# A change to a kernel

A Trainium2 kernel in raw Bass. Each change is traced through the code before it is run; then its result is given, and at the end why.

## The inputs

From the reference program:

~~~python
D_MODEL = 2048
BATCH = 1
SEQ = 256
DEPTH = 2
CHUNK = 64
EPS = 1e-6
N_BRANCH = 3
BRANCH_WIDTH = D_MODEL // 2
S5_WIDTH = BRANCH_WIDTH
S5_GROUP = 16
S5_GROUPS = S5_WIDTH // S5_GROUP
S5_STATE = 64
S5_BLOCK = 128
SSD_INNER = BRANCH_WIDTH
SSD_HEAD_DIM = 64
SSD_HEADS = SSD_INNER // SSD_HEAD_DIM
SSD_GROUPS = 2
SSD_STATE = 128
SSD_CONV = 4
SSD_CONV_DIM = SSD_INNER + 2 * SSD_GROUPS * SSD_STATE
ATT_HEAD_DIM = 64
ATT_HEADS = BRANCH_WIDTH // ATT_HEAD_DIM
ATT_KV_HEADS = 4
ATT_REP = ATT_HEADS // ATT_KV_HEADS
ATT_WIDTH = ATT_HEADS * ATT_HEAD_DIM
ATT_KV_WIDTH = ATT_KV_HEADS * ATT_HEAD_DIM
WINDOW = 128
WINDOW_CHUNKS = WINDOW // CHUNK
ROT_DIM = ATT_HEAD_DIM // 4
ROPE_THETA = 500000.0
IN_SIZES = (S5_WIDTH, S5_WIDTH, SSD_INNER, SSD_CONV_DIM, SSD_HEADS,
            ATT_WIDTH, ATT_KV_WIDTH, ATT_KV_WIDTH, ATT_WIDTH, N_BRANCH * D_MODEL)
D_IN = sum(IN_SIZES)
kernel_name = "hybrid_s5_ssd_swa_gated_trunk"
~~~

The reference program's inputs, by name, type and shape:

~~~text
x: float32 [1, 256, 2048]
norm_w: float32 [2, 2048]
w_in: float32 [2, 2048, 13328]
s5_a_re: float32 [2, 64, 64]
s5_a_im: float32 [2, 64, 64]
s5_b_re: float32 [2, 64, 64, 16]
s5_b_im: float32 [2, 64, 64, 16]
s5_c_re: float32 [2, 64, 16, 64]
s5_c_im: float32 [2, 64, 16, 64]
s5_d: float32 [2, 1024]
s5_log_dt: float32 [2, 64]
s5_w_glu: float32 [2, 1024, 1024]
s5_b_glu: float32 [2, 1024]
ssd_conv_w: float32 [2, 4, 1536]
ssd_conv_b: float32 [2, 1536]
ssd_dt_bias: float32 [2, 16]
ssd_a_log: float32 [2, 16]
ssd_d: float32 [2, 16]
ssd_norm_w: float32 [2, 1024]
att_q_norm: float32 [2, 64]
att_k_norm: float32 [2, 64]
att_sinks: float32 [2, 16]
w_branch: float32 [2, 3, 1024, 2048]
w_out: float32 [2, 2048, 2048]
~~~

## The kernel

This version passes the check below. Parts that the changes do not touch are left out, as marked.

~~~python
import math
from contextlib import ExitStack
import numpy as np
import concourse.bass as bass
from concourse import mybir
F32 = mybir.dt.float32
F32R = mybir.dt.float32r
ALU = mybir.AluOpType
ACT = mybir.ActivationFunctionType
AX = mybir.AxisListType
P = 128
D_MODEL, TOK, DEPTH = 2048, 256, 2
KT = D_MODEL // P
# ... lines 14 to 16 left out
LAG = 4
CH = TOK // LAG
ST = S5_GROUPS * S5_STATE // P
HEADS, KV_HEADS, HD = 16, 4, 64
CONV = 4
EPS = 1e-6
PAIR = 2048
WIDE = 512
QUAD = PAIR // WIDE
N_GROUP = 12
# ... lines 27 to 32 stand in the diff
PP = {}
# ... lines 34 to 39 left out
NPP = _at
# ... lines 41 to 47 stand in the diff
TWO_PI = 6.2831850
# ... lines 49 to 54 left out
def constants():
    c = np.zeros((P, NCC), np.float32)
    k = np.arange(P)
    def put(name, a):
        at, w = CC[name]
        c[:, at:at + w] = np.asarray(a, np.float32).reshape(P, w)
# ... lines 61 to 66 left out
    half = HD // 8
# ... lines 68 to 81 left out
    cos, sin = np.ones((P, TOK)), np.zeros((P, TOK))
    for h in (0, HD):
        for i in range(half):
            for r in (h + i, h + half + i):
                cos[r], sin[r] = np.cos(ang[:, i]), np.sin(ang[:, i])
    put("cos", cos)
# ... lines 88 to 93 stand in the diff
class Steps:
    def __init__(self, sem, names):
        self.sem, self.names, self.seen = sem, names, []
    def mark(self, ins, name):
        self.seen.append(name)
        ins.then_inc(self.sem, 1)
        return ins
# ... lines 101 to 105 left out
def program(nc, x, norm_w, params, consts, bdense, stream, xs_out, order):
    with ExitStack() as ctx:
        def sem(name):
            return ctx.enter_context(nc.semaphore(name))
# ... lines 110 to 113 left out
        def sb(name, shape, dt=F32):
            n = 4
            for d in shape[1:]:
                n *= d
            o = top[0]
            top[0] += (n + 31) // 32 * 32
            return at(name, shape, dt, o)
        o_raw = top[0]
# ... lines 122 to 129 stand in the diff
        cst = sb("cst", [P, NCC])
        par = sb("par", [P, NPP])
        nw = sb("nw", [P, DEPTH + 1, KT])
        kt = sb("kt", [P, 2, TOK])
        vt = sb("vt", [P, 2, TOK])
        rstd = sb("rstd", [P, TOK])
# ... lines 136 to 141 left out
# ... lines 142 to 147 stand in the diff
        prod2 = at("prod2", [P, 2, TOK], F32, o_proj + (SG + 4) * TOK * 4)
        state = at("state", [P, 2, 4, CH], F32, o_proj + (SG + 6) * TOK * 4)
        xc = sb("xc", [P, TOK])
        o_tt = top[0]
        tt = sb("tt", [P, TOK])
# ... lines 153 to 159 stand in the diff
        qh = sb("qh", [P, TOK])
        rq = sb("rq", [P, TOK])
# ... lines 162 to 171 stand in the diff
        ut = sb("ut", [P, 4, CH])
# ... lines 173 to 181 left out
        t5 = sb("t5", [P, TOK])
# ... lines 183 to 185 left out
        def al(name, shape, dt=F32):
            n = 4
            for d in shape[1:]:
                n *= d
            o = w0[0]
            w0[0] += (n + 31) // 32 * 32
            assert w0[0] <= nc.sbuf_usable_end
# ... lines 193 to 200 stand in the diff
        sv = al("sv", [P, 2, TOK])
        csr = al("csr", [P, TOK])
        w0[0] = work
        x_old = al("x_old", [P, KT, TOK])
# ... lines 205 to 208 left out
        ssq = al("ssq", [P, 2, 2 * TOK])
# ... lines 210 to 215 left out
        mm = ctx.enter_context(nc.psum_tensor("mm", [P, 2, 512], F32))
        bs = ctx.enter_context(nc.psum_tensor("bs", [P, 512], F32))
        by = ctx.enter_context(nc.psum_tensor("by", [P, 512], F32))
        b4 = ctx.enter_context(nc.psum_tensor("b4", [P, 512], F32))
        b5 = ctx.enter_context(nc.psum_tensor("b5", [P, 512], F32))
        b6 = ctx.enter_context(nc.psum_tensor("b6", [P, 512], F32))
# ... lines 222 to 224 left out
        ps_att = by[:, 256:512]
# ... lines 226 to 230 left out
        landed = [sem(f"landed{i}") for i in range(RAW)]
        hi_done = sem("hi_done")
# ... lines 233 to 238 stand in the diff
        branch_sum = sem("branch_sum")
# ... lines 240 to 244 left out
        par_in = sem("par_in")
# ... lines 246 to 255 left out
        x_new = sem("x_new")
# ... lines 257 to 267 left out
                s = Steps(sem({"P": "pe", "V": "vec", "A": "act", "G": "pool"}[e] + {"L": "_layer", "M": "_mix", "S": "_s5"}[kind]),
                          None if order is None else order[kind + e])
                steps[kind + e] = s
        LP, LV, LA, LG = (steps["L" + e] for e in "PVAG")
        MP, MV, MA, MG = (steps["M" + e] for e in "PVAG")
        SP, SV, SA, SGp = (steps["S" + e] for e in "PVAG")
        def C(name, w=None):
            a, n = CC[name]
            return cst[:, a:a + (w or n)]
        def PR(name, a=0, n=1):
            o = PP[name][0] + a
            return par[:, o:o + n]
# ... lines 280 to 282 left out
            def layer(self, L):
                for s in (LP, LV, LA, LG):
                    self.b[s] = self.e.snap((L + 2) * s.n)
# ... lines 286 to 294 left out
            def wait(self, s, name, back=0):
                self.e.wait_ge(s.sem, self.b[s] + (s.place(name) - back * s.n))
            def settle(self):
                self.e.sem_inc(passed, 1)
# ... lines 299 to 411 left out
        def _(e):
# ... lines 413 to 442 left out
                SGp.mark(e.tensor_tensor(four(tA[:]), chunk, times(cur5[:, 0:4]), ALU.mult), "ta")
# ... lines 444 to 508 left out
            with e.Fori(0, DEPTH) as L:
# ... lines 510 to 529 left out
                with e.Fori(0, 4) as I:
# ... lines 531 to 572 left out
                    W.wait(MG, "cur4")
# ... lines 574 to 579 stand in the diff
                W.settle()
                e.dma_start(x_old[:], xs_out[L]).then_inc(x_back, 16)
                e.wait_ge(x_sum, e.snap(L * 17 + 18))
                W.wait(LP, "ss")
# ... lines 584 to 593 left out
        def _(e):
            W = Where(e)
            for s in (LA, MA, SA):
                e.sem_inc(s.sem, 2 * s.n)
            e.sem_inc(gated, 2)
            for s in spilled:
                e.sem_inc(s, 16)
            def hi(nb, j):
                if isinstance(nb, int):
                    e.wait_ge(landed[j % RAW], 16 * (j // RAW + 1))
                else:
                    e.wait_ge(landed[j % RAW], nb[1] + 16 * (j // RAW))
                e.activation(w_hi[:, j % RAW, :], raw[:, j % RAW, :], ACT.Copy).then_inc(hi_done, 1)
            def start(L, off, I=None, g=0):
# ... lines 608 to 613 stand in the diff
                W.wait(S_, name + "_ln")
                S_.mark(e.activation(out, logs, ACT.Exp, scale=-0.5), name + "_r")
            def split_x(L, q):
                e.wait_ge(x_w, L * 16 + (4 * q + 4))
                e.activation(h_hi[:, 4 * q:4 * q + 4, :], proj[:, 32 + 4 * q:36 + 4 * q, :], ACT.Copy).then_inc(x_hi, 1)
            def squares(q):
                e.wait_ge(x_in[q], 16)
                for m in range(4 * q, 4 * q + 4):
                    e.activation(proj[:, 16 + m, :], proj[:, m, :], ACT.Square).then_inc(x_sq, 1)
# ... lines 623 to 633 left out
            with e.Fori(0, DEPTH) as L:
                W.layer(L)
                nb = start(L, 0)
                for n in range(16):
                    hi(nb, n + LEAD)
                    if n == 0:
                        inv_sqrt(LA, "rs", rstd[:], sv[:, 1, :], sv[:, 0, :], lambda: W.wait(LV, "rs_v"))
# ... lines 641 to 647 stand in the diff
                    if n == 1:
# ... lines 649 to 654 left out
                    if n == 15:
                        W.wait(LP, "cs")
# ... lines 657 to 685 left out
                def gelu_square():
                    W.wait(SV, "y5")
                    SA.mark(e.activation(t5[:], y5[:], ACT.Square), "y5sq")
                def gelu_tanh():
                    W.wait(SV, "g5b")
                    SA.mark(e.activation(t5[:], t5[:], ACT.Tanh, scale=GELU), "g5t")
                e.wait_ge(x_out, e.snap((L + 1) * 64))
# ... lines 693 to 700 stand in the diff
                        if s == 6:
                            gelu_square()
                            gelu_tanh()
                with e.Fori(0, 4) as I:
# ... lines 705 to 708 left out
                    def gate(g, tok):
                        if tok == 0:
                            e.wait_ge(gate_sum, gb + (g + 1))
                        else:
                            e.wait_ge(pair_done, nb[0] + (QUAD * g + QUAD + SPLIT))
                        e.wait_ge(spilled[tok], sb0 + 16 * g)
                        e.activation(gt[:, tok, :], mm[:, tok, :], ACT.Tanh, scale=rhalf[:, tok:tok + 1]).then_inc(gated, 1)
                    for c in range(2):
# ... lines 717 to 719 left out
                        def decay_exp():
                            W.wait(MV, "dd1")
                            MA.mark(e.activation(ex[:], ex[:], ACT.Exp), "ex")
# ... lines 723 to 736 left out
                        def pt_out(h):
                            W.wait(MP, "A2")
# ... lines 739 to 776 stand in the diff
                W.wait(MP, "A3")
# ... lines 778 to 782 left out
                def sg_tanh(j):
                    if j >= 2:
                        W.wait(LV, f"sg_b{j - 2}")
                    W.wait(LV, "sg_out")
                    LA.mark(e.activation(tsg[:, j % 2], proj[:, SG + 2 * j:SG + 2 * j + 2, :], ACT.Tanh, scale=0.5), f"sg_t{j}")
                def ssd_hi(q):
                    W.wait(LV, f"ssd_w{q}")
                    LA.mark(e.activation(ys[:, XS + 2 * q:XS + 2 * q + 2, :], proj[:, Z + 2 * q:Z + 2 * q + 2, :], ACT.Copy), f"ssd_hi{q}")
# ... lines 791 to 805 stand in the diff
# ... lines 806 to 809 left out
                    if n >= 8:
                        j = n - 8
                        e.wait_ge(pair_done, nb[0] + (n + 3))
# ... lines 813 to 864 left out
        def _(e):
# ... lines 866 to 869 left out
            def lo(nb, j):
                e.wait_ge(hi_done, nb + (j + 1))
                e.tensor_tensor(w_lo[:, j % RAW, :], raw[:, j % RAW, :], w_hi[:, j % RAW, :].bitcast(F32),
                                ALU.subtract).then_inc(lo_done, 1)
            def tt_(out, a, b, op):
                return e.tensor_tensor(out, a, b, op)
            def flat(a):
                return a.rearrange("p a b -> p (a b)")
            def newton(S, nm, y, t, v):
# ... lines 879 to 885 left out
# ... lines 886 to 891 stand in the diff
                    e.tensor_scalar(proj[:, 32 + m, :], proj[:, m, :], nw[:, 0, m:m + 1], None, ALU.mult).then_inc(x_w, 1)
            def rest_x(base, q):
                e.wait_ge(x_hi, base + (q + 1))
                tt_(h_lo[:, 4 * q:4 * q + 4, :], proj[:, 32 + 4 * q:36 + 4 * q, :],
                    h_hi[:, 4 * q:4 * q + 4, :].bitcast(F32), ALU.subtract).then_inc(x_lo, 1)
# ... lines 897 to 912 left out
            with e.Fori(0, DEPTH) as L:
# ... lines 914 to 1032 left out
                for n in range(16):
# ... lines 1034 to 1051 left out
                    elif 8 <= n < 14:
                        LV.mark(tt_(by_lag(proj[:, U + n - 8, :]), by_chunk(bank), by_chunk(rstd[:]), ALU.mult), f"in{n}")
                    elif n >= 14:
# ... lines 1055 to 1061 stand in the diff
                        s5_angles()
                    if n == 4:
# ... lines 1064 to 1073 stand in the diff
                    if n in (8, 9):
                        c_gamma(n - 8)
                    if n == 6:
                        W.wait(LP, "dt")
# ... lines 1078 to 1113 left out
                        chain(e.tensor_scalar(small[:, 9:10], C("half_pi"), 0.0, None, ALU.mult), "prep_end")
                e.wait_ge(in_read, e.snap(L * 34 + 2))
                W.settle()
                def s5_halves(I, more):
# ... lines 1118 to 1121 left out
                    def taps():
                        W.wait(SP, "KV")
                        W.wait(SP, "C", 1)
                        SV.mark(tt_(kb[:].rearrange("p t (g h) -> p t g h", g=8),
                                    bs[:, 256:256 + LAG * 16].rearrange("p (t h) -> p t h", t=LAG).unsqueeze(2).broadcast_to([P, LAG, 8, 16]),
                                    C("bmask").unsqueeze(1).unsqueeze(3).broadcast_to([P, LAG, 8, 16]), ALU.mult), "kb")
                    def back():
                        W.wait(SA, "cos")
                        W.wait(SV, "sim", 1)
                        SV.mark(tt_(prod[:], v, table(0), ALU.mult), "p1")
                        SV.mark(tt_(prod2[:], v, table(1), ALU.mult), "p2")
                    def inputs():
                        W.wait(SV, "p2")
                        SV.mark(tt_(prod[:, 0, :], prod[:, 0, :], prod2[:, 1, :], ALU.add), "vre")
                        SV.mark(tt_(prod[:, 1, :], prod[:, 1, :], prod2[:, 0, :], ALU.subtract), "vim")
                    def scan():
                        W.wait(SGp, "dec")
                        d = dec[:].rearrange("p j c -> p (j c)")
                        W.wait(SV, "vim")
                        SV.mark(e.tensor_tensor_scan(w2[:, 0, :], d, prod[:, 0, :], 0.0, ALU.mult, ALU.add), "wre")
                        SV.mark(e.tensor_tensor_scan(w2[:, 1, :], d, prod[:, 1, :], 0.0, ALU.mult, ALU.add), "wim")
                    def forth():
                        W.wait(SV, "wim")
                        W.wait(SP, "C", 1)
                        SV.mark(tt_(st2, w2, table(0), ALU.mult), "q1")
                        SV.mark(tt_(prod[:], w2, table(1), ALU.mult), "q2")
                    def states():
                        W.wait(SV, "q2")
                        SV.mark(tt_(st2[:, 0, :], st2[:, 0, :], prod[:, 1, :], ALU.subtract), "sre")
                        SV.mark(tt_(st2[:, 1, :], st2[:, 1, :], prod[:, 0, :], ALU.add), "sim")
                    u = flat(proj[:, bass.ds(I + (U + more), 1), :])
                    def out():
                        W.wait(SP, "C")
                        W.wait(SGp, "d")
                        SV.mark(e.scalar_tensor_tensor(y5[:], u, cur5[:, 16:17], ps_s5, ALU.mult, ALU.add), "y5")
                    def gelu_inner():
                        W.wait(SA, "y5sq")
                        SV.mark(e.tensor_scalar(t5[:], t5[:], 0.044715, 1.0, ALU.mult, ALU.add), "g5a")
                        W.wait(SV, "g5a")
                        SV.mark(tt_(t5[:], t5[:], y5[:], ALU.mult), "g5b")
                    def gelu():
                        W.wait(SA, "g5t")
                        SV.mark(e.scalar_tensor_tensor(u.rearrange("p (c l) -> p l c", l=LAG), t5[:].rearrange("p (l c) -> p l c", l=LAG), 1.0,
                                                       y5[:].rearrange("p (l c) -> p l c", l=LAG), ALU.add, ALU.mult), "s5g2")
# ... lines 1166 to 1176 stand in the diff
                            taps()
                            back()
# ... lines 1179 to 1191 left out
                with e.Fori(0, 4) as I:
# ... lines 1193 to 1196 left out
                    for c in range(2):
# ... lines 1198 to 1200 left out
                        def slot(k):
                            return flat(proj[:, bass.ds(i + k, 1), :])
# ... lines 1203 to 1229 left out
                        def att_sum():
                            W.wait(MA, "pes")
                            MV.mark(tt_(small[:, 24:28], small[:, 20:24], small[:, 16:20], ALU.add), "den")
                            W.wait(MV, "den")
                            W.wait(MA, "pn11", 1)
                            MV.mark(e.reciprocal(small[:, 28:32], small[:, 24:28]), "rden")
                        for t in range(6):
                            s = 6 * c + t
                            if t == 0:
                                W.wait(MG, "cur5")
# ... lines 1240 to 1245 stand in the diff
                                W.wait(MP, "xT")
                                W.wait(MV, "xc")
                                W.wait(MG, "cur1")
# ... lines 1249 to 1273 stand in the diff
                                st_make()
                                W.wait(MP, "q_rot")
# ... lines 1276 to 1312 stand in the diff
                                ys[:, XS + 2 * q:XS + 2 * q + 2, :].bitcast(F32), ALU.subtract), f"ssd_lo{q}")
                def glu_lo(j):
                    W.wait(LA, f"glu_hi{j}")
                    LV.mark(tt_(ys[:, 2 * j:2 * j + 2, :], proj[:, 2 * j:2 * j + 2, :],
# ... lines 1317 to 1324 stand in the diff
                            ssd_lo(3)
# ... lines 1326 to 1392 left out
                with e.Fori(0, 3) as I:
                    nb = e.snap(L * N_LAYER + N_OUT + I * 4)
                    e.wait_ge(x_back, e.snap((L + 1) * 16))
# ... lines 1396 to 1402 stand in the diff
                                        flat(nw[:, bass.ds(L + 1, 1), bass.ds(I * 4 + j, 1)]), None, ALU.mult).then_inc(x_w, 1)
                        lo(nb, j + LEAD)
                nb = e.snap(L * N_LAYER + N_OUT + 12)
                made, split, next_w = e.snap(L * 16), e.snap(L * 4 + 4), e.snap(L * 16 + 16)
                for j in range(4):
                    if j == 3:
                        e.wait_ge(x_w, next_w + 12)
# ... lines 1410 to 1416 stand in the diff
                                    ALU.mult).then_inc(x_w, 1)
# ... lines 1418 to 1424 left out
        def _(e):
            W = Where(e)
            for s in (LP, MP, SP):
                e.sem_inc(s.sem, 2 * s.n)
            e.sem_inc(pair_done, SPLIT)
            def prod3(out, whi, wlo, xhi, xlo, start, stop):
# ... lines 1431 to 1444 stand in the diff
            def units(nb, j, sides, before=None):
                e.wait_ge(lo_done, nb + (j + 1 + RAW))
# ... lines 1447 to 1454 left out
                ins.then_inc(pair_done, 1)
            def block(nb, j, sides, first, last, free, done, before=None):
                e.wait_ge(lo_done, nb + (j + 1 + RAW))
                for tok in range(2):
                    if first:
                        free(tok)
                    rows = slice(tok * P, tok * P + P)
# ... lines 1462 to 1472 left out
            with e.Fori(0, DEPTH) as L:
# ... lines 1474 to 1476 left out
                def first(q):
                    e.wait_ge(x_lo, x_parts + (q + 1))
                nb = e.snap(L * N_LAYER)
                for n in range(16):
# ... lines 1481 to 1487 left out
                    if n in (6, 7):
                        e.wait_ge(lo_done, nb + (n + 1 + RAW))
                        for t in range(2):
                            for k in range(BT):
                                w, tok, kt_ = slice(k * TOK, k * TOK + TOK), slice(t * P, t * P + P), (n - 6) * BT + k
                                ins = prod3((by, bs)[t][:, 0:TOK], h_hi[:, kt_, tok], h_lo[:, kt_, tok],
# ... lines 1494 to 1500 stand in the diff
                        LP.mark(e.matmul(b4[:, 0:TOK], C("ones"), ssum[:], start=True, stop=True), "ss")
                    if n == 3:
                        W.wait(LV, "rs_n4")
                        for t in range(2):
# ... lines 1505 to 1521 stand in the diff
                        W.wait(LV, "rtok")
# ... lines 1523 to 1595 left out
                with e.Fori(0, 4) as I:
# ... lines 1597 to 1602 left out
                    for c in range(2):
                        W.tile(L, I, c)
                        i = I * 2 + c
                        def ssd_y():
                            W.wait(MV, "ST")
                            for h in range(2):
                                e.matmul(ps_ssd[64 * h:64 * h + 64, :], xdt[:, 0, h, :], ex[:, h, 0:256], start=True, stop=False)
                            for h in range(2):
                                ins = e.matmul(ps_ssd[64 * h:64 * h + 64, 128:256], xdt[:, 1, h, :], ex[:, h, 256:384], start=False, stop=True)
                            MP.mark(ins, "ys")
# ... lines 1613 to 1628 left out
                        def a3():
                            W.wait(MA, "pt1")
# ... lines 1631 to 1636 left out
                        def halfway(t):
                            def stage(q):
                                if q == 2 and t == 1:
                                    W.wait(MA, "q_sq")
# ... lines 1641 to 1648 stand in the diff
                                if q == 3 and t == 5:
                                    a2()
                            return stage
                        for t in range(6):
                            s = 6 * c + t
                            q = s % QUAD
                            def free(tok):
                                if s == 0:
                                    e.wait_ge(in_read, in_done + tok)
                                e.wait_ge(gated, freed + (s // QUAD * 2 + tok + 1))
                            block(nb, s, lambda k: (h_hi[:, QUAD * q + k, :], h_lo[:, QUAD * q + k, :]), q == 0, q == QUAD - 1,
                                  free, gate_sum, halfway(t))
                            if t == 1:
                                W.wait(MV, "xc")
                                W.wait(MA, "pt1", 1)
                                for a in range(2):
                                    ins = e.transpose(b6[:, a * P:a * P + P], xc[:, a * P:a * P + P], C("ident"))
# ... lines 1666 to 1671 stand in the diff
                                kv()
# ... lines 1673 to 1676 left out
                for n in range(12):
                    if n < 8:
                        if n < 2:
                            e.wait_ge(gated, e.snap((L + 1) * N_GROUP * 2 + (n + 1)))
                        else:
                            W.wait(LV, f"sg{n - 2}")
                        pair(nb, n)
                    else:
                        if n == 8:
                            W.wait(LV, "g2_lo")
                        if n < 10:
                            W.wait(LV, ("sg6", "sg_out")[n - 8])
# ... lines 1689 to 1701 stand in the diff
                W.wait(LV, "ssd_lo3")
# ... lines 1703 to 1764 left out
    def states(a):
        return a.reshape(DEPTH, ST, 2, S5_STATE).transpose(0, 2, 3, 1).reshape(DEPTH, P, ST)
# ... lines 1767 to 1783 left out
        "q_norm": np.tile(i["att_q_norm"], (1, 2))[:, :, None], "k_norm": np.tile(i["att_k_norm"], (1, 2))[:, :, None],
# ... lines 1785 to 1816 left out
        for slot, br in enumerate(BRANCHES):
# ... lines 1818 to 1823 left out
        for slot, br in enumerate(BRANCHES):
# ... lines 1825 to 1843 left out
    order = None
    for _ in range(2):
        nc = _bacc.Bacc("TRN2", target_bir_lowering=False, num_devices=1, dynamic_dma_scratch_size=2048)
        order = program(nc, *declare(nc, arrays), order)
# ... lines 1848 to 1850 left out
~~~

## The check

Each version is built for the chip and then run in the instruction-level simulator with its race detector on. The run must end, and the outputs must be finite and agree with the reference within bounds. A version can fail by a data race, a semaphore race, a deadlock, NaN or inf, wrong values, a read of memory that it has not written, or a refusal by the build. The simulator fills memory that was never written with NaN and refuses most reads of bytes that still belong to an earlier tile.

## Change 1, to the kernel above

~~~diff
--- before.py
+++ after.py
@@ -27,6 +27,7 @@
 RAW, LEAD, SPLIT = 4, 3, 2
 N_BC, N_KV, N_U, N_IN, N_GATE = 0, 4, 8, 16, 48
 N_SG, N_GLU, N_BR, N_OUT, N_LAYER = 96, 104, 108, 132, 148
+N_JOIN = 40
 BRANCHES = (1, 2, 0)
 U, SG, Z, XS, Q, AG, BC = 0, 8, 16, 24, 32, 40, 48
 NSLOT = 52
@@ -41,7 +42,7 @@
 CC = {}
 _at = 0
 for _n, _w in (("tri", TOK), ("strict", P), ("ident", P), ("ones", P), ("blk", P), ("rot", P), ("amask", 384),
-               ("cos", TOK), ("sin", TOK), ("iota", TOK), ("bmask", 8), ("half_pi", 1), ("eps", 1)):
+               ("cos", TOK), ("sin", TOK), ("iota", TOK), ("bmask", 8), ("pick", 16), ("half_pi", 1), ("eps", 1)):
     CC[_n] = (_at, _w)
     _at += _w
 NCC = _at
@@ -88,6 +89,7 @@
     put("sin", sin)
     put("iota", np.broadcast_to(np.arange(TOK), (P, TOK)))
     put("bmask", (k[:, None] // S5_GROUP) == np.arange(8)[None, :])
+    put("pick", (k[:, None] % 32) == np.arange(16)[None, :])
     put("half_pi", np.full((P, 1), math.pi / 2))
     put("eps", np.full((P, 1), EPS))
     return c
@@ -122,8 +124,8 @@
         raw = sb("raw", [P, RAW, PAIR])
         w_lo = at("w_lo", [P, RAW, PAIR], F32R, o_raw)
         w_hi = sb("w_hi", [P, RAW, PAIR], F32R)
-        h_hi = sb("h_hi", [P, KT, TOK], F32R)
-        h_lo = sb("h_lo", [P, KT, TOK], F32R)
+        h_both = sb("h_both", [P, KT, 2, TOK], F32R)
+        h_lo, h_hi = h_both[:, :, 0, :], h_both[:, :, 1, :]
         o_proj = top[0]
         proj = sb("proj", [P, NSLOT, TOK])
         ys = at("ys", [P, NSLOT, TOK], F32R, o_proj)
@@ -142,6 +144,7 @@
         turn_hi = sb("turn_hi", [P, ST], F32R)
         dta = sb("dta", [P, 2, 2, 16])
         bgh = sb("bgh", [P, BT])
+        csb = sb("csb", [P, 3, 16])
         work = top[0]
         tab = at("tab", [P, 2, TOK], F32, o_proj + SG * TOK * 4)
         prod = at("prod", [P, 2, TOK], F32, o_proj + (SG + 2) * TOK * 4)
@@ -153,7 +156,6 @@
         xdt = at("xdt", [P, 2, 2, 64], F32, o_tt)
         ex = sb("ex", [P, 2, 384])
         crow = sb("crow", [P, 2, TOK])
-        csb = sb("csb", [P, 3, 16])
         pr = sb("pr", [P, 2, 384])
         pt = sb("pt", [P, 2, 384])
         qn = sb("qn", [P, TOK])
@@ -162,10 +164,10 @@
         rv = sb("rv", [P, TOK])
         tq = rq
         tz = sb("tz", [P, TOK])
-        ta = sb("ta", [P, TOK])
         kcur = sb("kcur", [P, TOK])
         vcur = sb("vcur", [P, 2, 64])
         gt = sb("gt", [P, 2, WIDE])
+        ta = sb("ta", [P, TOK])
         tA = sb("tA", [P, TOK])
         tB = sb("tB", [P, TOK])
         dec = sb("dec", [P, 4, CH])
@@ -193,8 +195,6 @@
             return at(name, shape, dt, o)
         sp = al("sp", [P, 12, ST])
         cw = al("cw", [P, 2, ST * 16])
-        wdt_hi = al("wdt_hi", [P, KT, 16], F32R)
-        wdt_lo = al("wdt_lo", [P, KT, 16], F32R)
         sd = al("sd", [P, 8, 32])
         kk = al("kk", [P, 4, 2 * TOK])
         bt = al("bt", [P, 2, TOK])
@@ -233,6 +233,9 @@
         lo_done = sem("lo_done")
         pair_done = sem("pair_done")
         in_read = sem("in_read")
+        lo_part = sem("lo_part")
+        joined = sem("joined")
+        x_part = sem("x_part")
         gate_sum = sem("gate_sum")
         gated = sem("gated")
         spilled = [sem(f"spilled{i}") for i in range(2)]
@@ -574,6 +577,12 @@
                     s5_tile(L, I, 4, lambda: values(0))
                     parameters(1)
                     values(1)
+                W.settle()
+                W.layer(L)
+                for q in range(1, 4):
+                    W.wait(LA, f"ssd_sq{q}")
+                    W.settle()
+                    LG.mark(e.tensor_tensor(ssq[:, 0, :], ssq[:, 0, :], ssq[:, 1, :], ALU.add), f"ssd_add{q}")
                 e.wait_ge(pair_done, e.snap(L * N_LAYER + N_BR + SPLIT))
                 e.wait_ge(x_copied, 16)
                 e.wait_ge(x_out, e.snap((L + 1) * 64))
@@ -608,6 +617,12 @@
                 if I is None:
                     return e.snap(L * N_LAYER + off), e.snap((L * (N_LAYER // RAW) + (off // RAW + 1)) * 16)
                 return e.snap(L * N_LAYER + I * g + off), e.snap((L * (N_LAYER // RAW) + I * (g // RAW) + (off // RAW + 1)) * 16)
+            e.sem_inc(joined, 1)
+            def part(n, done, count, half=ta):
+                e.wait_ge(pair_done, done)
+                e.wait_ge(joined, count)
+                W.settle()
+                e.activation(half[:], mm[:, n % 2, 0:256], ACT.Copy).then_inc(lo_part, 1)
             def inv_sqrt(S_, name, out, logs, v, wait):
                 wait()
                 S_.mark(e.activation(logs, v, ACT.Ln), name + "_ln")
@@ -641,7 +656,6 @@
                         e.wait_ge(par_in, e.snap((L + 1) * 16))
                         LA.mark(e.activation(sp[:, 0, :], PR("log_dt", 0, ST), ACT.Exp), "s5_dt")
                         LA.mark(e.activation(sd[:, 6, 0:16], PR("a_log", 0, 16), ACT.Exp), "exp_a")
-                        LA.mark(e.activation(wdt_hi[:], PR("w_dt", 0, KT * 16).rearrange("p (k c) -> p k c", k=KT), ACT.Copy), "wdt_hi")
                         LA.mark(e.activation(bgh[:], PR("b_glu", 0, BT), ACT.Copy, scale=0.5), "bgh")
                         W.wait(LV, "s5_ax")
                         LA.mark(e.activation(sp[:, 2, :], sp[:, 1, :], ACT.Tanh, scale=0.5), "s5_tanh")
@@ -693,8 +707,10 @@
                 W.settle()
                 with e.Fori(0, 4) as I:
                     nb = start(L, N_IN, I, 8)
+                    nj = e.snap(L * N_JOIN + I * 8 + 1)
                     W.s5(L, I, 0)
                     for s in range(8):
+                        part(s, nb[0] + (s + 3), nj + s)
                         hi(nb, s + LEAD)
                         if s == 0:
                             sines()
@@ -739,38 +755,41 @@
                             MA.mark(e.activation(pt[:, h], (b5, b6)[h][:, 0:384], ACT.Copy), f"pt{h}")
                         for t in range(6):
                             s = 6 * c + t
+                            if t == 0:
+                                W.wait(MV, "qh", 1)
+                                MA.mark(e.activation(tq[:], proj[:, bass.ds(i + Q, 1), :], ACT.Square), "q_sq")
                             if t == 4:
                                 att_exp()
                                 att_norm()
+                            if s % QUAD == QUAD - 1:
+                                gate(s // QUAD, 0)
+                            if t == 1:
+                                inv_sqrt(MA, "q", qh[:], rq[:], rv[:], lambda: W.wait(MV, "q_v"))
                             if t == 5:
                                 pt_out(0)
                                 pt_out(1)
                             if s % QUAD == QUAD - 1:
-                                gate(s // QUAD, 0)
                                 gate(s // QUAD, 1)
+                            if t == 1:
+                                decay_exp()
                             hi(nb, s + LEAD)
-                            if t == 0:
-                                W.wait(MV, "qh", 1)
-                                MA.mark(e.activation(tq[:], proj[:, bass.ds(i + Q, 1), :], ACT.Square), "q_sq")
-                            if t == 1:
-                                inv_sqrt(MA, "q", qh[:], rq[:], rv[:], lambda: W.wait(MV, "q_v"))
-                                decay_exp()
                             if t == 0:
                                 W.wait(MV, "conv3")
                                 W.wait(MP, "ys", 1)
                                 MA.mark(e.activation(tt[:], xc[:], ACT.Tanh, scale=0.5), "xc_tanh")
                             if s == 2:
                                 sines()
+                            if s == 9:
+                                gelu_square()
                             if t == 4:
                                 MA.mark(e.activation(tz[:], proj[:, bass.ds(i + Z, 1), :], ACT.Tanh, scale=0.5), "tz")
                                 MA.mark(e.activation(ta[:], proj[:, bass.ds(i + AG, 1), :], ACT.Tanh, scale=0.5), "ta")
+                            if s == 10:
+                                gelu_tanh()
                             if t == 5:
                                 W.wait(MV, "yatt")
                                 W.settle()
                                 MA.mark(e.activation(ys[:, bass.ds(i + AG, 1), :], proj[:, bass.ds(i + Q, 1), :], ACT.Copy), "end")
-                            if s == 9:
-                                gelu_square()
-                                gelu_tanh()
                 W.last_tile(L)
                 W.wait(SV, "s5g2")
                 W.wait(MV, "end")
@@ -791,15 +810,18 @@
                 def glu_hi(j):
                     W.wait(LV, f"glu_y{j}")
                     LA.mark(e.activation(ys[:, SG + 2 * j:SG + 2 * j + 2, :], proj[:, 2 * j:2 * j + 2, :], ACT.Copy), f"glu_hi{j}")
+                nj = e.snap(L * N_JOIN + 33)
                 for n in range(12):
+                    if n < 8:
+                        part(n, nb[0] + (n + 3), nj + n, t5)
                     hi(nb, n + LEAD)
                     if n == 1:
                         LA.mark(e.activation(g2_hi[:], proj[:, 0:BT, :], ACT.Copy), "g2_hi")
                     if 1 <= n < 5:
                         q = n - 1
                         if q >= 2:
-                            W.wait(LP, f"ssd_ss{q - 2}")
-                        LA.mark(e.activation(ssq[:, q % 2, :], proj[:, Z + 2 * q:Z + 2 * q + 2, :].rearrange("p a b -> p (a b)"),
+                            W.wait(LG, f"ssd_add{q - 1}")
+                        LA.mark(e.activation(ssq[:, min(q, 1), :], proj[:, Z + 2 * q:Z + 2 * q + 2, :].rearrange("p a b -> p (a b)"),
                                              ACT.Square), f"ssd_sq{q}")
                     if n == 5:
                         inv_sqrt(LA, "ssd", acc[:, 0, 0:TOK], nrm[:, 1, :], nrm[:, 0, :], lambda: W.wait(LV, "ssd_v"))
@@ -886,6 +908,12 @@
                 S.mark(tt_(y, y, t, ALU.mult), nm + "_n4")
                 W.wait(S, nm + "_n4")
             S_A = {LV: LA, MV: MA}
+            def join(out, n, count, order=lambda a: a, half=ta):
+                e.wait_ge(lo_part, count)
+                W.settle()
+                tt_(out, order(half[:]), order(mm[:, n % 2, 256:512]), ALU.add).then_inc(joined, 1)
+                e.wait_ge(joined, count + 1)
+                W.settle()
             def weigh(q):
                 e.wait_ge(x_in[q], 16)
                 for m in range(4 * q, 4 * q + 4):
@@ -1055,7 +1083,10 @@
                         tt_(by_lag(proj[:, U + n - 8, :]), by_chunk(bank), by_chunk(rstd[:]), ALU.mult).then_inc(in_read, 1)
                     if n == 5:
                         W.wait(LP, "dt_t")
-                        LV.mark(tt_(sv[0:16, 0, :], b6[0:16, 0:256], rstd[0:16, :], ALU.mult), "dt_s")
+                        for g in range(4):
+                            rows = slice(32 * g, 32 * g + 16)
+                            ins = tt_(sv[rows, 0, :], b6[rows, 0:256], rstd[rows, :], ALU.mult)
+                        LV.mark(ins, "dt_s")
                     if n:
                         lo(nb, n + LEAD)
                     if n == 0:
@@ -1064,10 +1095,6 @@
                         W.wait(LP, "rtok")
                         chain(e.tensor_copy(rtok[:], b5[:, 0:2]), "rtok")
                         chain(e.tensor_scalar(rhalf[:], rtok[:], 0.5, None, ALU.mult), "rhalf")
-                    if n == 1:
-                        W.wait(LA, "wdt_hi")
-                        LV.mark(tt_(wdt_lo[:], PR("w_dt", 0, KT * 16).rearrange("p (k c) -> p k c", k=KT), wdt_hi[:].bitcast(F32),
-                                    ALU.subtract), "wdt_lo")
                     if n == 2:
                         s5_gamma()
                         s5_powers()
@@ -1166,11 +1193,13 @@
                     return taps, back, inputs, scan, forth, states, out, gelu_inner, gelu
                 with e.Fori(0, 4) as I:
                     nb = e.snap(L * N_LAYER + N_IN + I * 8)
+                    nj = e.snap(L * N_JOIN + I * 8)
                     W.s5(L, I, 0)
                     taps, back, inputs, scan, forth, states, out, gelu_inner, gelu = s5_halves(I, 0)
                     for s in range(8):
-                        e.wait_ge(pair_done, nb + (s + 3))
-                        tt_(flat(proj[:, bass.ds(I * 8 + (16 + s), 1), :]), mm[:, s % 2, 0:256], rstd[:], ALU.mult).then_inc(in_read, 1)
+                        to = flat(proj[:, bass.ds(I * 8 + (16 + s), 1), :])
+                        join(to, s, nj + (s + 1))
+                        tt_(to, to, rstd[:], ALU.mult).then_inc(in_read, 1)
                         if s == 6:
                             out()
                         if s == 2:
@@ -1240,6 +1269,10 @@
                                 W.wait(MP, "xT", 1)
                                 W.wait(MV, "yz", 1)
                                 conv(xc[:], slot(XS), lambda k: cc[:, k:1 + k], MV, "conv")
+                                lo(nb, s + LEAD)
+                                W.wait(MA, "xc_tanh")
+                                MV.mark(e.scalar_tensor_tensor(xc[:], tt[:], 1.0, xc[:], ALU.add, ALU.mult), "xc")
+                                decays()
                             if t == 1:
                                 W.wait(MP, "q_ss")
                                 MV.mark(e.tensor_scalar(rv[:], b7[:, 0:256], 1.0 / HD, EPS, ALU.mult, ALU.add), "q_v")
@@ -1249,25 +1282,13 @@
                                 MV.mark(tt_(xdt[:], b6[:, 0:256].rearrange("p (a h d) -> p a h d", a=2, h=2),
                                             cc[:, 20:24].rearrange("p (a h) -> p a h", a=2).unsqueeze(3).broadcast_to([P, 2, 2, 64]),
                                             ALU.mult), "xdt")
-                            if t == 3:
-                                att_scores()
-                            if t == 4:
-                                att_sum()
-                            if t == 5:
-                                W.wait(MA, "tz")
-                                MV.mark(e.scalar_tensor_tensor(tz[:], tz[:], 1.0, slot(Z), ALU.add, ALU.mult), "zb")
-                                W.wait(MA, "ta")
-                                MV.mark(e.scalar_tensor_tensor(ta[:], ta[:], 1.0, slot(AG), ALU.add, ALU.mult), "ab")
-                                W.wait(MP, "A3")
-                                W.wait(MV, "ab")
-                                MV.mark(e.scalar_tensor_tensor(slot(Q), ps_att, 0.5, ta[:], ALU.mult, ALU.mult), "yatt")
-                            if s == 9:
-                                out()
-                            lo(nb, s + LEAD)
-                            if t == 0:
-                                W.wait(MA, "xc_tanh")
-                                MV.mark(e.scalar_tensor_tensor(xc[:], tt[:], 1.0, xc[:], ALU.add, ALU.mult), "xc")
-                                decays()
+                                if c:
+                                    forth()
+                                    states()
+                                newton(MV, "q", qh[:], rq[:], rv[:])
+                                W.wait(MP, "q_rot", 1)
+                                MV.mark(e.scalar_tensor_tensor(qn[:], slot(Q), PR("q_norm"), qh[:], ALU.mult, ALU.mult), "qn")
+                                lo(nb, s + LEAD)
                             if t == 2:
                                 W.wait(MV, "qn")
                                 MV.mark(tt_(qh[:], qn[:], C("cos"), ALU.mult), "q_c")
@@ -1276,37 +1297,47 @@
                                 MV.mark(tt_(rq[:], b7[:, 256:512], C("sin"), ALU.mult), "q_s")
                                 W.wait(MV, "q_s")
                                 MV.mark(tt_(qh[:], qh[:], rq[:], ALU.add), "qh")
+                                lo(nb, s + LEAD)
+                                if c:
+                                    out()
+                            if t == 3:
+                                att_scores()
+                                lo(nb, s + LEAD)
+                                if c:
+                                    gelu_inner()
                             if t == 4:
+                                att_sum()
                                 W.wait(MP, "ys")
                                 W.wait(MG, "cur4")
                                 MV.mark(e.scalar_tensor_tensor(xc[:], xc[:], cc[:, 27:28], ps_ssd, ALU.mult, ALU.add), "yv")
+                                lo(nb, s + LEAD)
+                                if not c:
+                                    taps()
+                                    back()
                             if t == 5:
+                                W.wait(MA, "tz")
+                                MV.mark(e.scalar_tensor_tensor(tz[:], tz[:], 1.0, slot(Z), ALU.add, ALU.mult), "zb")
+                                W.wait(MA, "ta")
+                                MV.mark(e.scalar_tensor_tensor(ta[:], ta[:], 1.0, slot(AG), ALU.add, ALU.mult), "ab")
+                                if not c:
+                                    inputs()
+                                    scan()
+                                else:
+                                    gelu()
+                                W.wait(MP, "A3")
+                                W.wait(MV, "ab")
+                                MV.mark(e.scalar_tensor_tensor(slot(Q), ps_att, 0.5, ta[:], ALU.mult, ALU.mult), "yatt")
                                 MV.mark(e.scalar_tensor_tensor(slot(Z), xc[:], 0.5, tz[:], ALU.mult, ALU.mult), "yz")
+                                lo(nb, s + LEAD)
                                 W.wait(MA, "end")
                                 MV.mark(tt_(flat(ys[:, bass.ds(i + Q, 1), :]), slot(Q),
                                             flat(ys[:, bass.ds(i + AG, 1), :]).bitcast(F32), ALU.subtract), "end")
-                            if s == 4:
-                                taps()
-                                back()
-                            if s == 5:
-                                inputs()
-                                scan()
-                            if s == 6:
-                                forth()
-                                states()
-                            if t == 1:
-                                newton(MV, "q", qh[:], rq[:], rv[:])
-                                W.wait(MP, "q_rot", 1)
-                                MV.mark(e.scalar_tensor_tensor(qn[:], slot(Q), PR("q_norm"), qh[:], ALU.mult, ALU.mult), "qn")
-                            if s == 9:
-                                gelu_inner()
-                            if s == 10:
-                                gelu()
                 W.last_tile(L)
                 W.wait(MP, "A3")
                 W.wait(SGp, "end")
                 W.wait(MG, "end")
                 nb = e.snap(L * N_LAYER + N_SG)
+                nj = e.snap(L * N_JOIN + 32)
                 def ssd_lo(q):
                     W.wait(LA, f"ssd_hi{q}")
                     LV.mark(tt_(ys[:, Z + 2 * q:Z + 2 * q + 2, :], proj[:, Z + 2 * q:Z + 2 * q + 2, :],
@@ -1317,8 +1348,8 @@
                                 ys[:, SG + 2 * j:SG + 2 * j + 2, :].bitcast(F32), ALU.subtract), f"glu_lo{j}")
                 for n in range(12):
                     if n < 8:
-                        e.wait_ge(pair_done, nb + (n + 3))
-                        LV.mark(tt_(proj[:, SG + n, :], mm[:, n % 2, 0:256], rstd[:], ALU.mult), "sg_out" if n == 7 else f"sg{n}")
+                        join(proj[:, SG + n, :], n, nj + (n + 1), half=t5)
+                        LV.mark(tt_(proj[:, SG + n, :], proj[:, SG + n, :], rstd[:], ALU.mult), "sg_out" if n == 7 else f"sg{n}")
                     else:
                         if n == 9:
                             ssd_lo(2)
@@ -1396,7 +1427,10 @@
                     for j in range(4):
                         e.wait_ge(pair_done, nb + (j + 3))
                         x_tile = flat(proj[:, bass.ds(I * 4 + j, 1), :])
-                        tt_(x_tile, mm[:, j % 2, 0:256], flat(x_old[:, bass.ds(I * 4 + j, 1), :]), ALU.add).then_inc(x_new, 1)
+                        tt_(x_tile, mm[:, j % 2, 0:256], flat(x_old[:, bass.ds(I * 4 + j, 1), :]), ALU.add).then_inc(x_part, 1)
+                        e.wait_ge(x_part, e.snap(L * 16 + I * 4 + (j + 1)))
+                        W.settle()
+                        tt_(x_tile, x_tile, mm[:, j % 2, 256:512], ALU.add).then_inc(x_new, 1)
                         e.wait_ge(x_new, e.snap(L * 16 + I * 4 + (j + 1)))
                         W.settle()
                         e.tensor_scalar(flat(proj[:, bass.ds(I * 4 + j + 32, 1), :]), x_tile,
@@ -1410,7 +1444,10 @@
                         rest_x(split, 0)
                         rest_x(split, 1)
                     e.wait_ge(pair_done, nb + (j + 3))
-                    tt_(proj[:, 12 + j, :], mm[:, j % 2, 0:256], x_old[:, 12 + j, :], ALU.add).then_inc(x_new, 1)
+                    tt_(proj[:, 12 + j, :], mm[:, j % 2, 0:256], x_old[:, 12 + j, :], ALU.add).then_inc(x_part, 1)
+                    e.wait_ge(x_part, made + (13 + j))
+                    W.settle()
+                    tt_(proj[:, 12 + j, :], proj[:, 12 + j, :], mm[:, j % 2, 256:512], ALU.add).then_inc(x_new, 1)
                     e.wait_ge(x_new, made + (13 + j))
                     W.settle()
                     e.tensor_scalar(proj[:, 44 + j, :], proj[:, 12 + j, :], flat(nw[:, bass.ds(L + 1, 1), 12 + j:13 + j]), None,
@@ -1431,14 +1468,18 @@
                 e.matmul(out, whi, xlo, start=start, stop=False)
                 e.matmul(out, wlo, xhi, start=False, stop=False)
                 return e.matmul(out, whi, xhi, start=False, stop=stop)
-            def pair(nb, j, before=None, after=None, out=None):
+            def pair(nb, j, before=None, after=None, out=None, both=True):
                 e.wait_ge(lo_done, nb + (j + 1 + RAW))
                 for k in range(KT):
                     if before and k % 4 == 0:
                         before(k // 4)
                     w = slice(k * P, k * P + P)
-                    ins = prod3(mm[:, j % 2, 0:256] if out is None else out, w_hi[:, j % RAW, w], w_lo[:, j % RAW, w], h_hi[:, k, :], h_lo[:, k, :],
-                                k == 0, k == KT - 1)
+                    if not both:
+                        ins = prod3(mm[:, j % 2, 0:256] if out is None else out, w_hi[:, j % RAW, w], w_lo[:, j % RAW, w], h_hi[:, k, :], h_lo[:, k, :],
+                                    k == 0, k == KT - 1)
+                        continue
+                    e.matmul(mm[:, j % 2, :], w_hi[:, j % RAW, w], h_both[:, k].rearrange("p a t -> p (a t)"), start=k == 0, stop=False)
+                    ins = e.matmul(mm[:, j % 2, 256:512], w_lo[:, j % RAW, w], h_hi[:, k, :], start=False, stop=k == KT - 1)
                     if after and k % 4 == 3 and k < KT - 1:
                         ins.then_inc(after, 1)
                 ins.then_inc(pair_done, 1)
@@ -1494,7 +1535,7 @@
                                             w_hi[:, n % RAW, w], w_lo[:, n % RAW, w], kt_ == 0, kt_ == KT - 1)
                         ins.then_inc(pair_done, 1)
                     else:
-                        pair(nb, n, first if n == 0 else None, out=(by, bs)[n - 2][:, 0:TOK] if n in (2, 3) else None)
+                        pair(nb, n, first if n == 0 else None, both=False, out=(by, bs)[n - 2][:, 0:TOK] if n in (2, 3) else None)
                     if n == 1:
                         e.wait_ge(const_in, 16)
                         e.wait_ge(x_sum, xs)
@@ -1505,17 +1546,20 @@
                             ins = e.matmul(b5[:, t:t + 1], rstd[:, t * P:t * P + P], C("ident", 1), start=True, stop=True)
                         LP.mark(ins, "rtok")
                     if n == 4:
-                        W.wait(LV, "wdt_lo")
-                        for k in range(KT):
-                            ins = prod3(b6[0:16, 0:256], wdt_hi[:, k, :], wdt_lo[:, k, :], h_hi[:, k, :], h_lo[:, k, :],
-                                        k == 0, k == KT - 1)
+                        e.wait_ge(par_in, e.snap((L + 1) * 16))
+                        W.settle()
+                        for k4 in range(0, KT, 4):
+                            for side in (h_lo, h_hi):
+                                for g in range(4):
+                                    k = k4 + g
+                                    ins = e.matmul(b6[32 * g:32 * g + 16, 0:256], PR("w_dt", 16 * k, 16), side[:, k, :].bitcast(F32),
+                                                   start=k4 == 0 and side is h_lo, stop=k4 == KT - 4 and side is h_hi)
                         LP.mark(ins, "dt_t")
                     if n == 6:
                         W.wait(LV, "dt_s")
                         W.settle()
                         for t in range(2):
-                            ins = e.matmul(b6[:, 256 + t * 16:272 + t * 16], sv[0:16, 0, t * P:t * P + P], C("ident")[0:16, 0:16],
-                                           start=True, stop=True)
+                            ins = e.matmul(b6[:, 256 + t * 16:272 + t * 16], sv[:, 0, t * P:t * P + P], C("pick"), start=True, stop=True)
                         LP.mark(ins, "dt")
                     if n == 5:
                         W.wait(LV, "powers")
@@ -1641,8 +1685,6 @@
                                     W.wait(MV, "q_s", 1)
                                     W.wait(MV, "sc1", 1)
                                     MP.mark(e.matmul(b7[:, 0:256], C("blk"), tq[:], start=True, stop=True), "q_ss")
-                                if q == 2 and t == 4:
-                                    ssd_y()
                                 if q == 2 and t == 3:
                                     W.wait(MV, "qn")
                                     MP.mark(e.matmul(b7[:, 256:512], C("rot"), qn[:], start=True, stop=True), "q_rot")
@@ -1666,6 +1708,7 @@
                                 MP.mark(ins, "xT")
                             if t == 3:
                                 a1()
+                                ssd_y()
                             if t == 5:
                                 a3()
                             if s == 3:
@@ -1689,13 +1732,11 @@
                         else:
                             W.wait(LA, f"glu_t{2 * n - 19}")
                         units(nb, n, [(g2_hi, g2_lo)] * 2)
-                    if 2 <= n < 6:
-                        q = n - 2
-                        W.wait(LA, f"ssd_sq{q}")
+                    if n == 5:
+                        W.wait(LG, "ssd_add3")
                         for a in range(2):
-                            ins = e.matmul(b4[:, 0:256], C("ones"), ssq[:, q % 2, a * 256:a * 256 + 256],
-                                           start=(q == 0 and a == 0), stop=(q == 3 and a == 1))
-                        LP.mark(ins, f"ssd_ss{q}")
+                            ins = e.matmul(b4[:, 0:256], C("ones"), ssq[:, 0, a * 256:a * 256 + 256], start=a == 0, stop=a == 1)
+                        LP.mark(ins, "ssd_ss3")
                 sides = [(ys[:, SG:SG + BT, :], ys[:, U:U + BT, :]), (ys[:, XS:XS + BT, :], ys[:, Z:Z + BT, :]),
                          (ys[:, AG:AG + BT, :], ys[:, Q:Q + BT, :])]
                 W.wait(MV, "end")
~~~

### Trace

1. Hunks in order.
- Constants: `N_JOIN = 40` and a 16-column constant `pick`.
- Memory: `h_both` replaces `h_hi`/`h_lo`; `csb` moves before `work`; `ta` moves behind `gt`; `wdt_hi`/`wdt_lo` go.
- Semaphores: `lo_part`, `joined`, `x_part`.
- Pool: three `ssd_add` steps on `ssq[:, 0]`.
- ScalarE: `part` copies `mm[:, n % 2, 0:256]` into `ta` or `t5`; gates and exponentials are reordered; `ssd_sq` slots change.
- VectorE: `join`; four-quadrant `dt_s`; the mix body is reordered; output sums use `x_part`.
- TensorE: `pair` becomes a 512-column matmul plus a 256-column one; dt uses four column strips; `ssd_y` moves behind `a1`; one `ssd_ss3` is left.

2. Does `h_both` keep the product? `h_both[:, k]` flattens to 512 fp32r columns, lo then hi. `mm[:, j % 2, :]` is 512 fp32, exactly one 2 KiB bank. Columns 0:256 get whi·lo. Columns 256:512 get whi·hi, then wlo·hi. Only k = 0's wide matmul has start, so it clears the bank before anything is added. The lower half never carries `stop=True`; the Trainium skill's page on PSUM says last_mm has no observable effect on hardware. The sum of both halves is the three-product result.

3. Does a reader still take only one half? The first 16 units pass `both=False`. N_IN readers use `join`, SG readers use `join`, and both output loops add 0:256 and then 256:512. In the `not both` branch `continue` skips `after`, but the printed first-16 call gives no `after`. Every printed reader is covered.

4. Counts. `joined` starts at 1. In N_IN with L=0, I=0: ScalarE's nj = 1, so part 0 waits joined ≥ 1, and lo_part becomes 1. VectorE's nj = 0, so join 0 waits lo_part ≥ 1, makes joined 2, and waits ≥ 2. At I=3, s=7: part waits 32, lo_part becomes 32, joined becomes 33. SG n=0: part waits 33, join waits lo_part 33, joined becomes 34. SG n=7 ends at joined 41. L=1 starts with nj = 41. Exact. `x_part` waits 1..12 in the loop, then made+13..16, and 17 at L=1: exact.

5. Can ScalarE and VectorE meet in one mm bank? VectorE reads bank n%2 only after `lo_part`, which completes ScalarE's read. ScalarE's next read is of the other bank and waits for joined. For SG, TensorE returns to the bank after `sg{n-2}`, which follows the join. For N_IN the freeing increment sits on the multiply after the join. The TensorE wait itself is left out. Closed as printed.

6. Who else uses the temporary? In N_IN it is `ta`. Offsets from `work`: xc, tt to 2048; ex 5120; crow 7168; pr 10240; pt 13312; qn, qh, rq 16384; rv 17408; tz 18432; kcur 19456; vcur 19968; gt 24064. So `ta` is at 24064. Preparation tensors: sp 1536, cw to 5632, sd 6656, kk 14848, bt 16896, sv 18944, csr 19968. They end below `ta`. The last mix read of `ta` is `yatt`, for which ScalarE waits before "end". For SG it is `t5`: ScalarE waits `W.wait(SV, "s5g2")`, its last read. The overlay at `t5` is partly left out.

7. dt. Group g writes `b6[32g:32g+16]` from k = 0,4,8,12 + g, both sides. Start is set once per strip, at k4=0 with h_lo, and strips lie in different quadrants, so no start clears another. Starts 0/32/64/96 are legal strips. The operands are plain fp32 on both sides. The next matmul reads all of `sv[:, 0]`: are rows 16:32 of each quadrant written? `inv_sqrt(LA, "rs", ..., sv[:, 0, :], ...)` reads the whole plane after `rs_v`, so all rows hold finite values, and `pick` is zero for them. `pick[k, k%32]` sums the four strips. TensorE now waits `par_in` itself. The reload of `par` is left out, though dt_t precedes dt_s and the preparation end.

8. ssq. sq0 goes to slot 0, sq1 to slot 1. Pool waits sq1, and ScalarE completes in queue order, so sq0 is covered. sq2 overwrites slot 1 after add1, sq3 after add2. TensorE waits add3 after pair 5; ScalarE gets sq3 out at n=4, needing only pair 4. No cycle. Pool's initial credit for LG is in left-out lines; `layer` already handles LG.

9. N_IN cycle? ScalarE now must do part(s), after `gelu_tanh` of s=6, before join 7 can pass. `gelu_tanh` needs g5b. If `gelu_inner` came at s=7, this would hang; its place is among left-out lines. The old mix code has out, square and inner all in the same step s=9, and ScalarE's s=6 pair matches that pattern. Nothing printed shows a cycle.

10. Mix cycles. VectorE at t=2 now waits `q_rot` before lo(s+3). `q_rot` is in block s=3 (c=0), which needs lo 3, issued at s=0; for c=1 it is block 9, with lo 9 issued at s=6. Block 8 needs gates from ScalarE at s=7, issued before hi(10). ScalarE's t=1 waits `q_v` and `dd1`, both issued before VectorE's newton. At t=4 `ys` needs block 3 or 9 and `ST` from t=2. `gelu_inner` at s=9 waits y5sq, which needs y5 from s=8. `gelu_tanh` at s=10 precedes `gelu` at s=11. All advance.

11. Does moving `ssd_y` open a bank conflict? At s=3 TensorE now runs a1, ssd_y, then `kv()`; before, kv came ahead of ssd_y, so `ys` covered kv. VectorE's `yv` waits `ys` and Pool's `cur4` and reads `ps_ssd`, while kv may be writing `bs[:, 256:...]`. If `ps_ssd` lay in bs, that would be an unordered same-bank pair, which the Trainium skill's PSUM page calls a collision even at disjoint columns. The definition of `ps_ssd` is left out; only `ps_att = by[:, 256:512]` is printed. A place beside it in by would avoid kv. This stays unproved.

12. Weighing. Counts, values, layout and printed waits agree. The riskiest new access is ScalarE's read of mm beside VectorE's join, closed by `e.wait_ge(lo_part, count)`. The residual risk is the kv/yv bank pair, then the hidden place of `gelu_inner`. The forecast is a pass, with a data race the likeliest alternative.

Verdict before the run: it passes the check (chance of passing: 66 in 100).

### Result

The version passed the check. It also gave the right result on a Trainium2 chip.

## Why change 1 passed

A near version failed with a data race:

~~~text
RaceCondition: Single-core race (core 0)
WRITE(csb_79) without proper synchronization with prior op READ(kk_109) which is DVE instruction #187, but this WRITE is only synchronized with DVE instructions through #175.
Prior Instruction I-3897 : DVE TensorTensor wait:S[vec_layer]>=R[DVE_tmp_3894] out=[dt.float32@kt_58_set:[[512, 128], [1, 512]]] in=[dt.float32@kk_109_set:[[2048, 128], [1, 512]], dt.float32@kk_109_set+1536:[[2048, 128], [1, 512]]] op=AluOpType.add  update:S[vec_layer]++1
Current Instruction I-2245 : ACT Activation out=[dt.float32@csb_79_set:[[48, 128], [1, 32]]] in=[dt.float32@b7_set+256:[[512, 128], [1, 32]], 0, -1, 0] func=ActivationFunctionType.Copy  update:S[act_layer]++1
~~~

From that version to this one:

~~~diff
--- before.py
+++ after.py
@@ -145,4 +145,5 @@
         dta = sb("dta", [P, 2, 2, 16])
         bgh = sb("bgh", [P, BT])
+        csb = sb("csb", [P, 3, 16])
         work = top[0]
         tab = at("tab", [P, 2, TOK], F32, o_proj + SG * TOK * 4)
@@ -156,5 +157,4 @@
         ex = sb("ex", [P, 2, 384])
         crow = sb("crow", [P, 2, TOK])
-        csb = sb("csb", [P, 3, 16])
         pr = sb("pr", [P, 2, 384])
         pt = sb("pt", [P, 2, 384])
~~~

The weak place is the 192-byte `csb`, which ScalarE fills after `W.wait(LP, "cs")`. Dropping `wdt_hi` and `wdt_lo` takes 2048 bytes out of the overlay.

Counted from `work` (the reset of `w0[0]` before `sp` is left out, but the message fits it), the near version has xc, tt, ex and crow ending at 7168, so `csb` holds 7168 to 7360. sp, cw and sd end at 6656, so `kk` spans 6656 to 14848. The read in DVE #187 takes kk's first 2048 bytes, 6656 to 8704, and so covers all of `csb`. The ScalarE copy from b7 into `csb` was ordered only through DVE #175. The message names both sides.

In the earlier passing kernel the two wdt tensors pushed `kk` to 8704. `csb` then lay inside `wdt_lo`, 6656 to 7680. Its printed reader was TensorE's dt product at n == 4. The skill page on TensorE has matmuls complete in program order, so `W.wait(LP, "cs")` covered that read.

Here `csb = sb("csb", [P, 3, 16])` stands before `work = top[0]`, so no tensor laid out from `work` shares its bytes, and no new wait is needed. The deciding rule comes from the message: a write needs an order after an earlier read of the same bytes. The addresses come from the code. The version also gave the right result on the chip.

The trace in hindsight. The forecast was right, but no step tested the move of `csb`: step 1 lists it and step 6 starts the layout with it already gone. Steps 4, 5 and 10 closed the join counts, the bank reuse and the wait order.

Step 3, "The first 16 units pass `both=False`": false, 14 do; n = 6 and 7 call `prod3` directly with swapped operands.

Steps 5, 6, 7, 8, 9 and 11 each rested partly on left-out lines. The run ended, so it settles that the place of `gelu_inner` in step 9 makes no hang. Step 11's kv/yv bank pair stays unproved: nothing shown says that the race detector compares banks rather than bytes, and the chip run shows only right results.

To carry over. When tensors are removed from an overlaid region, recompute what each buffer sharing it now overlaps, and check that the wait before its first write covers the last reader of the new neighbour, not only of the old one.
